# A change to a kernel

A Trainium2 kernel in raw Bass. Each change is traced through the code before it is run; then its result is given, and at the end why.

## The inputs

From the reference program:

~~~python
D_MODEL = 2048
BATCH = 1
SEQ = 512
DEPTH = 2
DEC_BATCH = 8
DEC_SEQ = 1
PAST_LEN = 2048
PAGE_SIZE = 128
N_EVEN = (DEPTH + 1) // 2
N_ODD = DEPTH // 2
BRANCH = D_MODEL // 2
HA = 4
DVA = BRANCH // HA
DKA = DVA // 2
GLA_RANK = 16
GLA_TAU = 16.0
GLA_CHUNK = 64
HB = 4
DVB = BRANCH // HB
DKB = DVB // 2
RET_CHUNK = 128
ROPE_BASE = 10000.0
HC = 8
DC = BRANCH // HC
SB_BLOCK = 128
SB_OFFSET_NEAR = 4.0
SB_OFFSET_FAR = 10.0
DG = 8
DGC = BRANCH // DG
D_CHUNK = 128
RMS_EPS = 1e-6
EVEN_SIZES = (HA * DKA, HA * DKA, HA * DVA, GLA_RANK, HA * DVA, HB * DKB, HB * DKB, HB * DVB, HB * DVB)
ODD_SIZES = (HC * DC, HC * DC, HC * DC, HC * DC, BRANCH, BRANCH, BRANCH)
W_EVEN = HA * DVA + HB * DVB
W_ODD = HC * DC + BRANCH
kernel_name = 'hybrid_gla_retnet_stickbreak_chunkmlp_step'
~~~

The reference program's inputs, by name, type and shape:

~~~text
x_prompt: float32 [1, 512, 2048]
x_sample: float32 [8, 1, 2048]
state_gla: float32 [1, 8, 4, 128, 256]
state_ret: float32 [1, 8, 4, 128, 256]
cache_k: float32 [1, 160, 128, 8, 128]
cache_v: float32 [1, 160, 128, 8, 128]
page_table: int32 [8, 16]
c_prompt: float32 [1, 2048]
c_sample: float32 [8, 2048]
e_norm_g: float32 [1, 2048]
e_w_ada: float32 [1, 2048, 6144]
e_b_ada: float32 [1, 6144]
e_w_in: float32 [1, 2048, 6160]
e_w_a2: float32 [1, 16, 512]
e_b_a: float32 [1, 512]
e_gla_norm_g: float32 [1, 1024]
e_ret_norm_g: float32 [1, 1024]
e_w_out: float32 [1, 2048, 2048]
o_norm_g: float32 [1, 2048]
o_w_ada: float32 [1, 2048, 6144]
o_b_ada: float32 [1, 6144]
o_w_in: float32 [1, 2048, 7168]
o_q_norm_g: float32 [1, 128]
o_k_norm_g: float32 [1, 128]
o_sb_offset: float32 [1, 8]
o_v_norm_g: float32 [1, 1024]
o_w_s: float32 [1, 8, 128, 128]
o_b_s: float32 [1, 8, 128]
o_w_out: float32 [1, 2048, 2048]
~~~

## The kernel

This version passes the check below. Parts that the changes do not touch are left out, as marked.

~~~python
from contextlib import ExitStack
import numpy as np
import concourse.bass as bass
from concourse import mybir
F32 = mybir.dt.float32
F32R = mybir.dt.float32r
I32 = mybir.dt.int32
ALU = mybir.AluOpType
ACT = mybir.ActivationFunctionType
P = 128
D = 2048
KC = D // P
T = 512
# ... lines 14 to 16 left out
NT = T // P
HEADS = 4
# ... lines 19 to 22 left out
HC = 8
# ... lines 24 to 28 left out
SB_OFF = {0: 0, 1: 512, 3: 896, 2: 1024}
SB_ALL = 1280
# ... lines 31 to 55 left out
def constants():
# ... lines 57 to 66 left out
        m, last = to_mid[:, n * CH], upto[:, n * CH + CH - 1]
# ... lines 68 to 74 left out
    pick = np.zeros((P, HC))
    for q in range(4):
        for e in range(2):
            pick[32 * q + 2 * q + e, 4 * e + q] = 1.0
    c["pick"] = pick
# ... lines 80 to 89 left out
    m, last = CH // 2, CH
    sm = np.zeros((HEADS, 32))
    for tile in range(NT):
# ... lines 93 to 97 left out
CHIP = ("ident", "cum_mid", "cum_small", "chunk_mask", "below", "from_key", "upto_t", "swap", "pick", "fold9")
def build(nc, a, o, cst):
    ctx = ExitStack()
    with ctx:
        def sb(name, shape, dt=F32):
            return ctx.enter_context(nc.sbuf_tensor(name, shape, dt))
        sems = {}
        def s(name):
            if name not in sems:
                sems[name] = ctx.enter_context(nc.semaphore(name))
            return sems[name]
# ... lines 109 to 118 left out
        cm = {k: sb("c_" + k, list(cst[k].shape)) for k in CHIP}
        ident = cm["ident"]
        ones = sb("ones", [P, P])
        mod = [sb("mod0", [P, 48, 9]), sb("mod1", [P, 48, 9])]
        cols = sb("cols", [P, 154])
        per_head = sb("per_head", [P, 3, HC])
# ... lines 125 to 127 left out
        def region(n):
            at = used[0]
            used[0] += n
            assert used[0] <= 16600, used[0]
            return arena[:, at:at + n]
        mrow = region(512)
        G = [region(N) for _ in range(6)]
        t0_at = used[0]
        tmp = [region(N) for _ in range(5)]
        base = used[0]
        la = region(NT * T).rearrange("p (t k) -> p t k", t=NT)
# ... lines 139 to 141 left out
        vtok = region(NT * 256).rearrange("p (t d) -> p t d", t=NT)
        ktok = region(NT * P).rearrange("p (t d) -> p t d", t=NT)
        carry = region(8 * 256).rearrange("p (n d) -> p n d", n=8)
        st = region(8 * 256).rearrange("p (n d) -> p n d", n=8)
        S = region(2 * 256).rearrange("p (n d) -> p n d", n=2)
        sdec = region(32)
        lah = region(512).rearrange("p (t k) -> p t k", t=NT)
        sct = region(512).rearrange("p (t k) -> p t k", t=NT)
# ... lines 150 to 152 left out
        def values(i, b):
            if not (isinstance(i, int) and i == 2 * HEADS - 1):
# ... lines 155 to 170 left out
        za = region(SB_ALL)
        ktok1 = region(512).rearrange("p (t d) -> p t d", t=NT)
        vtok1 = region(512).rearrange("p (t d) -> p t d", t=NT)
        vntok = tmp[2][:, 0:T].rearrange("p (t d) -> p t d", t=NT)
        wst = region(P)
# ... lines 176 to 178 left out
        brow = mrow
        qb = region(1024)
# ... lines 181 to 185 left out
        g01, g23, g45 = (arena[:, 512 + 2 * N * n:512 + 2 * N * n + 2 * N] for n in range(3))
        OS = region(64).rearrange("p (h b) -> p h b", h=HC)
        GS = region(64).rearrange("p (h b) -> p h b", h=HC)
        zs = [region(128), mod[0].rearrange("p c n -> p (c n)")[:, 248:376]]
# ... lines 190 to 195 stand in the diff
        ptab = sb("ptab", [1, NB * NPAGE], I32)
        yrow = arena[0:NB, base:base + D]
        yo = [arena[:, base + D + 512 * n:base + D + 512 * n + 512] for n in range(2)]
        pt = [ctx.enter_context(nc.psum_tensor(f"pt{n}", [P, 2, 512], F32)) for n in range(2)]
        m012 = ctx.enter_context(nc.psum_tensor("m012", [P, 1536], F32))
        m3 = ctx.enter_context(nc.psum_tensor("m3", [P, 512], F32))
        M = [m012[:, 512 * n:512 * n + 512] for n in range(3)] + [m3[:, :]]
# ... lines 203 to 221 left out
        def by_turn(i, turns, value):
            if isinstance(i, int):
# ... lines 224 to 228 left out
        def unit(name, i, u):
            sl = slot_of[place(name, i if isinstance(i, int) else 1, u)]
# ... lines 231 to 239 left out
        def before(name, i, u, turns):
# ... lines 241 to 243 left out
            js = [i] if isinstance(i, int) else range(*turns)
# ... lines 245 to 255 left out
        class Chain:
            def __init__(self, eng, name):
                self.eng, self.name, self.base, self.at, self.n = eng, name, 0, 0, 0
            def body(self, i, first, per):
                self.at, self.n = self.base + (i - first) * per, 0
            def end(self, iters, per):
                assert self.n == per, (self.name, self.n)
                self.base += iters * per
                self.at, self.n = self.base, 0
            def __call__(self, ins):
                ins.then_inc(s(self.name), 1)
                self.n += 1
                self.eng.wait_ge(s(self.name), self.at + self.n)
            def straight(self):
                self.base, self.at, self.n = self.base + self.n, self.base + self.n, 0
# ... lines 271 to 274 left out
        def _(sp):
# ... lines 276 to 279 left out
            def load(name, i, u, src, turns):
# ... lines 281 to 287 left out
                sp.dma_start(raw[:, sl, :].rearrange("p (c n) -> p c n", c=src.shape[1]), src)\
                    .then_inc(s(f"raw{sl}"), 16)
            def load_tile(name, i, u, hh, w, col, turns=None):
                load(name, i, u, w[:, 8 * hh:8 * hh + 8, bass.ds(col, P)], turns)
            def load_mod(name, i, u, n, w, col, turns=None):
                load(name, i, u, w[:, 2 * n:2 * n + 2, bass.ds(col, 512)], turns)
# ... lines 294 to 314 left out
            at = 0
            for name, k in (("e_norm_g", 16), ("o_norm_g", 16), ("e_gla_norm_g", 8), ("e_ret_norm_g", 8),
                            ("o_v_norm_g", 8), ("o_q_norm_g", 1), ("o_k_norm_g", 1)):
                first(rowb[at:at + k, :], a[name].rearrange("o (r c) -> (o r) c", c=P))
                at += k
# ... lines 320 to 328 left out
            for n, src in enumerate((a["o_sb_offset"][0, :], a["o_w_s"][0, :, 0, 0], a["o_b_s"][0, :, 0])):
                with nc.allow_non_contiguous_dma(reason="eight scalars"):
                    const(per_head[:, n, :], src.partition_broadcast(P))
# ... lines 332 to 432 left out
        def _(pe):
            def mm(out, lhsT, rhs, start=True, stop=True):
                return pe.matmul(out, lhsT, rhs, start=start, stop=stop, skip_group_check=True)
# ... lines 436 to 443 left out
            def tile_unit(name, i, u, hh, par, stage, mix=None, turn_=None, part=(0, 8), half=None):
                b = unit_ready(name, i, u)
                turn_ = hh if turn_ is None else turn_
                for k in range(*part):
                    c, at = 8 * hh + k, 8 * turn_ + k
                    if stage is not None:
                        pe.wait_ge(s("act_ready"), 16 * stage + at + 1)
# ... lines 451 to 518 left out
            def feature_sum(src, big, small_, done):
                mm(big, ones[:, :], src[:, 0:T])
                mm(small_, ones[:, :], src[:, T:N]).then_inc(s(done), 1)
# ... lines 522 to 541 left out
            def decay_gates():
# ... lines 543 to 545 left out
                for t in range(3):
                    last = mm(M[t], ra_rows[:, P * t:P * t + P], wa2)
# ... lines 548 to 550 left out
                mm(M[0], ra_rows[:, 3 * P:4 * P], wa2)
                for h in range(HEADS):
                    last = mm(M[1][:, 8 * h:8 * h + 8], wa2[:, P * h:P * h + P], ra_rows[:, T:N])
                last.then_inc(s("la_x"), 1)
                yield
            def first0(i, gla):
                pe.wait_ge(s("evac"), i * 6 + (T_L0 + 2))
                if isinstance(i, int) and i == 0:
# ... lines 559 to 562 left out
                for t in range(NT):
# ... lines 564 to 572 left out
                if gla:
                    pe.wait_ge(s("lah"), i + 1)
                    for t in range(NT):
                        mm(M[0][:, P * t:P * t + P], lah[:, t, :], cm["cum_mid"][:, :])
                        last = mm(M[1][:, 6 * t:6 * t + 6], lah[:, t, :], cm["cum_small"][:, :])
                    last.then_inc(s("cum"), 1)
                else:
                    mm(M[0], cm["swap"][:, :], G[2][:, 0:T])
                    mm(M[1], cm["swap"][:, :], G[3][:, 0:T])
                    mm(M[2][:, 0:8], cm["swap"][:, :], G[2][:, T:N])
                    mm(M[2][:, 8:16], cm["swap"][:, :], G[3][:, T:N]).then_inc(s("swapped"), 1)
# ... lines 584 to 587 left out
                for t in range(NT):
                    tr(M[0][:, P * t:P * t + P], G[3][:, P * t:P * t + P])
                for t in range(NT):
                    last = mm(M[2][:, P * t:P * t + P], G[3][:, P * t:P * t + P], G[2][:, P * t:P * t + P])
# ... lines 592 to 595 left out
            def key_values(i, half):
# ... lines 597 to 600 left out
                for n in range(4 * half, 4 * half + 4):
                    r = CH * (n % 2)
                    last = mm(M[n % 2][:, 128 * (n % 4 - n % 2):128 * (n % 4 - n % 2) + 256],
                              ktok[r:r + CH, n // 2, :], vtok[r:r + CH, n // 2, :])
                last.then_inc(s("kv"), 1)
            def rest0(i):
# ... lines 607 to 610 left out
                for e in range(2):
                    for q in range(4):
                        last = mm(M[2][32 * q:32 * q + 32, 256 * e:256 * e + 256], q32, st[:, 2 * q + e, :])
# ... lines 614 to 616 left out
                for t in range(NT):
                    mm(M[t // 2][:, 256 * (t % 2):256 * (t % 2) + 256], sct[:, t, :], vtok[:, t, :],
                       start=(t % 2 == 0), stop=False)
                for n in range(1, NCH):
                    r, t = CH * (n % 2), n // 2
                    last = mm(M[t // 2][r:r + CH, 256 * (t % 2):256 * (t % 2) + 256], G[2][:, CH * n:CH * n + CH],
# ... lines 623 to 628 left out
                for d in range(2):
                    for t in range(NT):
                        tr(M[d][:, P * t:P * t + P], rows[:, t, P * d:P * d + P])
                    for e in range(2):
                        last = mm(M[2][:, 8 * d + 4 * e:8 * d + 4 * e + 4], rows[:, 4 + e, P * d:P * d + P],
                                  cm["pick"][:, 4 * e:4 * e + 4])
# ... lines 635 to 646 left out
            rest = rest0(2 * HEADS - 1)
            l0(2 * HEADS - 1, last_passed(rest0(2 * HEADS - 2), first0(2 * HEADS - 1, False), rest), FINE)
            for u, part in ((0, (0, 4)), (0, (4, 8)), (1, (0, 4)), (1, (4, 8)),
# ... lines 650 to 654 left out
                if u == 0:
                    go_on(rest)
                if u == 1 and part[0] == 0:
                    finish(rest)
# ... lines 659 to 662 left out
            def l1a_mix():
                for n in range(L1A_STEPS):
                    for r in range(4):
                        if n == Q_SUM[r]:
                            pe.wait_ge(s("q_sq"), r + 1)
                            for t in range(2):
                                mm(M[t], ones[:, :], tmp[t][:, 0:T])
                                last = mm(M[2][:, 8 * t:8 * t + 8], ones[:, :], tmp[t][:, T:N])
# ... lines 671 to 675 left out
            mix = l1a_mix()
            for j in range(4):
                walk("l1a", j, L1A_ORDER, j * 4 + T_L1A, T_L1A % 2, stage=2 if j == 0 else None, mix=mix)
            finish(mix)
# ... lines 680 to 686 stand in the diff
                if k == 0:
                    pe.wait_ge(s("s_weight"), i + 1)
                for p in (2 * k, 2 * k + 1):
                    slot = value_slot(p)
                    pe.wait_ge(s(f"page{slot}"), value_loads(i, p) * 16)
                    for q in range(4):
                        last = mm(M[3][32 * q:32 * q + NB, 0:256], wv[:, 8 * p:8 * p + 8],
                                  pages[:, slot, 256 * q:256 * q + 256], start=(p == 0), stop=(p == NPAGE - 1))
                    last.then_inc(s("v_free"), 1)
# ... lines 696 to 708 stand in the diff
                    feature_sum(tmp[4], M[0], M[1][:, 0:8], "vd_ss")
                value_pages(i, 0)
                yield
                pe.wait_ge(s("k_sq"), i + 1)
                if first:
# ... lines 714 to 724 stand in the diff
                pe.wait_ge(s("evac"), i * 5 + (T_L1B + 2))
                pe.wait_ge(s("kn"), i + 1)
                for t in range(NT):
                    tr(M[0][:, P * t:P * t + P], G[0][:, P * t:P * t + P])
# ... lines 729 to 735 left out
                for b in range(NT):
                    mm(m012[:, SB_OFF[b]:SB_OFF[b] + T - P * b], G[0][:, P * b:P * b + P], tmp[1][:, P * b:T])
# ... lines 738 to 742 left out
                yield
                value_pages(i, 5)
                pe.wait_ge(s("rest"), i + 1)
                for b in range(NT):
# ... lines 747 to 755 stand in the diff
                yield
                value_pages(i, 7)
                pe.wait_ge(s("weight"), i + 1)
                for b in range(NT):
# ... lines 760 to 767 stand in the diff
                mix = mix1(i)
                walk("l1b", i, L1B_ORDER, i * 5 + T_L1B, (T_L1B + odd) % 2, mix=mix)
                finish(mix)
            l1b(0, 0)
# ... lines 772 to 775 left out
            def last_pick():
                pick(8)
                yield
            def transposed(j, t):
                pe.wait_ge(s("evac"), j * 2 + (T_OUT1 + t + 1))
                if not (isinstance(j, int) and j == 0):
# ... lines 782 to 784 left out
                for q in range(NT):
# ... lines 786 to 807 left out
        def _(act):
# ... lines 809 to 811 left out
            def hi(name, i, u):
# ... lines 813 to 815 left out
                if not (isinstance(n, int) and n < 2):
                    act.wait_ge(s("pe_tile"), n - 1)
                f(w_hi[:, tile_no(name, i if isinstance(i, int) else 0, u) % 2, :], raw[:, sl, :], ACT.Copy).then_inc(s("split_hi"), 1)
# ... lines 819 to 855 left out
            for t in range(NT):
# ... lines 857 to 893 left out
            def first0(i, gla):
                if gla:
                    f(lah, la[:, :, bass.ds(i * P, P)], ACT.Copy).then_inc(s("lah"), 1)
# ... lines 897 to 900 left out
                if gla:
# ... lines 902 to 905 left out
                    f(small[:, 24:32], sdec[:, bass.ds(i * NB, NB)], ACT.Copy).then_inc(s("decay"), 1)
# ... lines 907 to 910 left out
                f(ktok, M[0].rearrange("p (t d) -> p t d", t=NT), ACT.Copy).then_inc(s("ktok"), 1)
# ... lines 912 to 946 left out
            rest = rest0(2 * HEADS - 1)
# ... lines 948 to 1028 left out
            def mix1(i, odd):
# ... lines 1030 to 1048 left out
                else:
                    act.wait_ge(s("gated"), i)
# ... lines 1051 to 1060 left out
                f(vtok1, M[1].rearrange("p (t d) -> p t d", t=NT), ACT.Copy).then_inc(s("tok_a"), 1)
# ... lines 1062 to 1064 left out
                f(za, za, ACT.Ln, bias=1.0).then_inc(s("z_l"), 1)
# ... lines 1066 to 1082 left out
                f(za, z, ACT.Exp).then_inc(s("w_e"), 1)
# ... lines 1084 to 1102 left out
            act.wait_ge(s("g1_clamp"), HC)
            sigmoid(pair_c).then_inc(s("g1_sig"), 1)
            act.wait_ge(s("pe_tile"), tile_no("out1", 0, 0))
            for c in TAKE1:
                if c == TAKE1[0]:
                    act.wait_ge(s("gated"), HC - 1)
                if c == KC - 1:
                    act.wait_ge(s("gated"), HC)
# ... lines 1111 to 1113 left out
            act.wait_ge(s("kv_out"), 64 * HC)
# ... lines 1115 to 1137 left out
        def _(dve):
            step = Chain(dve, "dve_step")
            tt, ts_, stt, copy = dve.tensor_tensor, dve.tensor_scalar, dve.scalar_tensor_tensor, dve.tensor_copy
# ... lines 1141 to 1154 left out
            def mod_add(group, layer, col, bank):
                dve.wait_ge(s("mod_col"), group + 1)
                tt(mod[layer][:, bass.ds(col, 4), :], bank[:, 0:36].rearrange("p (j n) -> p j n", j=4),
                   cols[:, bass.ds(col + C_BADA[layer], 4)].unsqueeze(2).to_broadcast([P, 4, 9]),
                   ALU.add).then_inc(s("mod_read"), 1)
# ... lines 1160 to 1192 left out
            def norm(k, part):
# ... lines 1194 to 1201 left out
                tt(h4, h4, mod[k][:, cs, 1:9], ALU.add).then_inc(s("ns"), 1)
# ... lines 1203 to 1211 left out
                for c in range(4 * part, 4 * part + 4):
# ... lines 1213 to 1216 left out
                    stt(act_lo[:, c, 0:T], tmp[c % 4][:, 0:T], mod[k][:, c, 0:1],
                        act_hi[:, c, 0:T].bitcast(F32), ALU.add, ALU.subtract).then_inc(s("act_ready"), 1)
            def take(stage, c, at=None):
                dve.wait_ge(s("act_hi"), 16 * stage + (c if at is None else at) + 1)
# ... lines 1221 to 1223 left out
            dve.memset(ones[:, :], 1.0).then_inc(s("ones"), 1)
            dve.memset(M[2], 0.0)
            step(dve.memset(M[3], 0.0))
            dve.wait_ge(s("ones"), 1)
# ... lines 1228 to 1245 left out
            for c in range(KC):
# ... lines 1247 to 1249 left out
                else:
                    dve.wait_ge(s("x_acc"), c)
                    tt(tmp[4], tmp[4], tmp[2 + c % 2], ALU.add).then_inc(s("x_acc" if c < KC - 1 else "x_sq"), 1)
# ... lines 1253 to 1289 left out
            def evac0(i, mixing):
                def evac(k, x):
                    to = L0_TO[k]
# ... lines 1293 to 1304 left out
            def first0(i, gla):
# ... lines 1306 to 1314 left out
                else:
# ... lines 1316 to 1322 left out
                    tt(g23, g23, pair_a, ALU.add).then_inc(s("rotated"), 1)
                    dve.wait_ge(s("rotated"), i + (1 - HEADS))
                copy(q32[:, 0:NB], G[2][:, T:N])
                tt(G[2][:, 0:T], G[2][:, 0:T], up, ALU.mult)
                tt(G[3][:, 0:T], G[3][:, 0:T], down, ALU.mult).then_inc(s("qk"), 1)
                yield
                dve.wait_ge(s("st_in"), i * 16 + 16)
                step(tt(st, st, small[:, 24:32].unsqueeze(2).to_broadcast([P, NB, 256]), ALU.mult))
                yield
                dve.wait_ge(s("sc"), i + 1)
                stt(sct, M[2].rearrange("p (t k) -> p t k", t=NT), BIG,
                    cm["chunk_mask"][:, :].unsqueeze(1).to_broadcast([P, NT, P]), ALU.min, ALU.mult)\
                    .then_inc(s("sct"), 1)
                dve.wait_ge(s("vb_in"), 16 * 2 * HEADS + 32 if isinstance(i, int) and i == 2 * HEADS - 1
                            else i * 16 + 16)
                for b in range(NB):
                    stt(st[:, b, :], values(i, b), G[3][:, T + b:T + b + 1], st[:, b, :], ALU.mult, ALU.add)\
# ... lines 1340 to 1343 left out
            def state_steps(i, half):
                dve.wait_ge(s("kv"), i * 2 + (half + 1))
                for n in range(4 * half, 4 * half + 4):
                    at = 6 * (n // 2) + n % 2
                    kv = M[n % 2][:, 128 * (n % 4 - n % 2):128 * (n % 4 - n % 2) + 256]
                    if n == 0:
                        ts_(S[:, 0, :], kv, small[:, at + 4:at + 5], None, ALU.mult).then_inc(s("s_step"), 1)
                    else:
                        step(ts_(tmp[4][:, 0:256], kv, small[:, at + 4:at + 5], None, ALU.mult))
                        if n >= 2:
                            dve.wait_ge(s("carry"), i * 7 + (n - 1))
                        elif n == 1 and not (isinstance(i, int) and i == 0):
                            dve.wait_ge(s("s_out"), i * 16)
                        stt(S[:, n % 2, :], S[:, (n - 1) % 2, :], small[:, at + 2:at + 3], tmp[4][:, 0:256],
                            ALU.mult, ALU.add).then_inc(s("s_step"), 1)
                        dve.wait_ge(s("s_step"), i * 8 + (n + 1))
            def rest0(i):
                state_steps(i, 1)
                yield
                def squares(ts):
                    for t in ts:
                        sq = vtok[:, t, :] if t < 4 else pair_c[:, 256 * (t - 4):256 * (t - 3)]
                        last = dve.tensor_tensor_reduce(sq, rows[:, t, :], rows[:, t, :], 1.0, 0.0,
                                                        ALU.mult, ALU.add, rs[:, t:t + 1])
# ... lines 1368 to 1376 left out
                tt(rows, rows, rs.unsqueeze(2).to_broadcast([P, 6, 256]), ALU.mult).then_inc(s("o_n"), 1)
                yield
                dve.wait_ge(s("g_sig"), i + 1)
                tt(g45, g45, pair_c, ALU.mult).then_inc(s("g_done"), 1)
# ... lines 1381 to 1383 left out
                for d in range(2):
                    to = wide[:, bass.ds(i * 2 + d, 1), :].rearrange("p c n -> p (c n)")
                    by = cols[:, bass.ds(i * 2 + (C_MIX + d), 1)]
                    stt(to[:, T:N].rearrange("p (q e) -> p e q", e=2),
                        M[2][:, 8 * d:8 * d + 8].rearrange("p (e q) -> p e q", e=2), by,
                        G[4 + d][:, T:N].rearrange("p (q e) -> p e q", e=2), ALU.mult, ALU.mult)
                    stt(to[:, 0:T], M[d], by, G[4 + d][:, 0:T], ALU.mult, ALU.mult).then_inc(s("mixed"), 1)
# ... lines 1391 to 1400 left out
            with dve.Fori(2, HEADS) as i:
                step.body(i, 2, 8)
                l0(i, passed(rest0(i - 1), first0(i, True)), True, True)
            step.end(HEADS - 2, 8)
            l0(HEADS, passed(rest0(HEADS - 1), first0(HEADS, False)), True, False)
            step.straight()
            with dve.Fori(HEADS + 1, 2 * HEADS - 1) as i:
                step.body(i, HEADS + 1, 10)
                l0(i, passed(rest0(i - 1), first0(i, False)), True, False)
            step.end(HEADS - 2, 10)
            rest = rest0(2 * HEADS - 1)
            l0(2 * HEADS - 1, last_passed(rest0(2 * HEADS - 2), first0(2 * HEADS - 1, False), rest), True, False,
               (0, 1), FINE)
            step.straight()
            def residual(l, x, j, t, y):
# ... lines 1416 to 1418 left out
                gate = mod[l][:, bass.ds(j * 2 + (32 + t), 1), :].rearrange("p c n -> p (c n)")
                stt(y[:, 0:T], yt[:, 0:T], gate[:, 0:1], G[t][:, 0:T], ALU.mult, ALU.add)
                step(tt(yt[:, T:N], yt[:, T:N], gate[:, 1:9], ALU.mult))
                return tt(y[:, T:N], yt[:, T:N], G[t][:, T:N], ALU.add)
            def add_squares(j, t, first=False, last=False):
# ... lines 1424 to 1426 left out
                else:
                    dve.wait_ge(s("y_acc"), j * 2 + t)
                    tt(tmp[4], tmp[4], tmp[2 + t], ALU.add).then_inc(s("x_sq" if last else "y_acc"), 1)
# ... lines 1430 to 1437 left out
            def evac_out0(j):
                def evac(k, x):
                    dve.wait_ge(s("evac"), j * 2 + (T_OUT0 + k))
                    return residual(0, x, j, k, wide[:, bass.ds(j * 2 + k, 1), :].rearrange("p c n -> p (c n)"))
# ... lines 1442 to 1451 left out
            go_on(rest)
# ... lines 1453 to 1458 left out
            finish(rest)
# ... lines 1460 to 1468 left out
            with dve.Fori(1, 8) as j:
                step.body(j, 1, 4)
                out0(j)
            step.end(7, 4)
# ... lines 1473 to 1478 left out
            step.straight()
            def gelu_arg(y, x):
                step(ts_(y, y, 0.044715, 1.0, ALU.mult, ALU.add))
                step(stt(y, y, GELU, x, ALU.mult, ALU.mult))
# ... lines 1483 to 1489 stand in the diff
                    kpage = pages[:, slot, P * h:P * h + P]
                    last = dve.tensor_tensor_reduce(kpage, kpage, qb[:, P * h:P * h + P], 1.0, 0.0,
                                                    ALU.mult, ALU.add, to[:, 8 * p + h:8 * p + h + 1])
                last.then_inc(s("k_free"), 1)
            def key_pages(b, k, to):
                for p in (2 * k, 2 * k + 1):
                    key_page(b, p, to)
            def pair(r):
                return g23 if r % 2 else g01
            def value_gate(r, k):
# ... lines 1500 to 1503 left out
                if k == 1:
                    dve.wait_ge(s("vd_sig"), r + 1)
                    tt(g, g, pair_b, ALU.mult).then_inc(s("vd_g"), 1)
                    dve.wait_ge(s("vd_g"), r + 1)
                    step(copy(wide[:, 2 * r + 8:2 * r + 10, :].rearrange("p c n -> p (c n)"), g))
                if k == 3:
                    dve.wait_ge(s("vd_g2"), r + 1)
                    step(tt(tmp[4], tmp[4], tmp[2], ALU.add))
                    tt(tmp[4], tmp[4], tmp[3], ALU.add).then_inc(s("vd_sq"), 1)
                    dve.wait_ge(s("vd_sq"), r + 1)
            def l1a_mix():
                for n in range(L1A_STEPS):
# ... lines 1516 to 1523 left out
                    if n == Q_SUM[3] + 1:
                        copy(qcol.rearrange("p (b h) -> p h b", b=NB), wide[:, 0:HC, T:N]).then_inc(s("q_col"), 1)
# ... lines 1526 to 1534 left out
            def masks(x):
                for off in (0, 512, 896, 1024):
                    last = tt(x[:, off:off + P], x[:, off:off + P], cm["below"][:, :], ALU.mult)
                return last
            def rows_kept(n):
                dve.wait_ge(s("v_free"), n * 16)
                copy(orow, M[3][:, 0:256]).then_inc(s("orow"), 1)
# ... lines 1542 to 1548 stand in the diff
                tt(G[2], G[2], tmp[3], ALU.mult)
                step(tt(G[3], G[3], tmp[4], ALU.mult))
                step(tt(G[4], G[4], G[3], ALU.mult))
                step(ts_(tmp[2][:, T:N], tmp[2][:, T:N], per_head[:, 1, bass.ds(hd, 1)],
                         per_head[:, 2, bass.ds(hd, 1)], ALU.mult, ALU.add))
                to = wide[:, bass.ds(hd + 8, 1), :].rearrange("p c n -> p (c n)")
# ... lines 1555 to 1561 stand in the diff
                first = isinstance(i, int) and i == 0
                zi, zn = zs[odd], zs[1 - odd]
                def keys(at):
                    if at in KEYS_AT and not last:
                        key_pages(i + 1, KEYS_AT.index(at), zn)
                def v_normed():
                    stt(tmp[2], wide[:, bass.ds(i + 8, 1), :].rearrange("p c n -> p (c n)"),
                        cols[:, bass.ds(i + C_VN, 1)], G[5], ALU.mult, ALU.mult).then_inc(s("vn"), 1)
                zv = zi.rearrange("p (g h) -> p g h", h=HC)
                dve.wait_ge(s("k_free"), i * 16 + 16)
                step(stt(zv, zv, SCALE, per_head[:, 0:1, :].to_broadcast([P, NPAGE, HC]), ALU.mult, ALU.add))
                stt(zsa, zi, -1.0, zi, ALU.mult, ALU.max).then_inc(s("zs_abs"), 1)
                if first:
                    value_gate(3, 1)
# ... lines 1576 to 1583 stand in the diff
                tt(later[:, 0:112], zsa[:, 8:120], zsa[:, 16:128], ALU.add)
                step(copy(later[:, 112:120], zsa[:, 120:128]))
                for d in (2, 4):
                    step(tt(later[:, 0:120 - 8 * d], later[:, 0:120 - 8 * d], later[:, 8 * d:120], ALU.add))
                tt(later[:, 0:56], later[:, 0:56], later[:, 64:120], ALU.add).then_inc(s("s_later"), 1)
                keys(1)
                yield
                dve.wait_ge(s("s_sum"), i + 1)
                tt(zi, zi, M[3][:, 256:384], ALU.subtract).then_inc(s("s_lw"), 1)
                if first:
                    value_gate(3, 3)
                else:
                    gate(i)
# ... lines 1597 to 1602 stand in the diff
                yield
                if first:
                    dve.wait_ge(s("rv"), 1)
                    v_normed()
                else:
# ... lines 1608 to 1610 left out
                tt(wst, M[2][:, 0:P], cm["upto_t"][:, :], ALU.mult)
# ... lines 1612 to 1614 left out
                keys(4)
                yield
                dve.wait_ge(s("p1"), i + 1)
                copy(vntok, M[2].rearrange("p (t d) -> p t d", t=NT)).then_inc(s("tok_v"), 1)
                keys(5)
                yield
                dve.wait_ge(s("z"), i + 1)
                step(ts_(z, m012[:, 0:SB_ALL], SCALE, per_head[:, 0, bass.ds(i, 1)], ALU.mult, ALU.add))
                step(masks(z))
# ... lines 1624 to 1633 stand in the diff
                gelu_arg(tmp[0], G[4]).then_inc(s("u_u"), 1)
                yield
                dve.wait_ge(s("between"), i + 1)
                tt(z, z, m012[:, 0:SB_ALL], ALU.subtract).then_inc(s("lw"), 1)
                keys(9)
                dve.wait_ge(s("w_e"), i + 1)
                masks(za).then_inc(s("weight"), 1)
                yield
                dve.wait_ge(s("u_sig"), i + 1)
                tt(G[4], G[4], tmp[0], ALU.mult)
# ... lines 1644 to 1646 left out
                keys(10)
                yield
            def l1b(i, odd, last=False):
                mix = mix1(i, odd, last)
                walk("l1b", i, L1B_ORDER, None, mix=mix)
                finish(mix)
# ... lines 1653 to 1662 stand in the diff
            for n, c in enumerate(TAKE1):
                if n == 4:
                    gate(HC)
                if c == 0:
                    rows_picked(8)
                    dve.wait_ge(s("mixed1"), HC)
                    tt(wide[:, 0:HC, T:N], OS, GS, ALU.mult).then_inc(s("mixed1_all"), 1)
                take(3, c, n)
            step.straight()
            def row(j, t):
                dve.wait_ge(s("y1_t"), j * 2 + (t + 1))
                copy(yrow[:, bass.ds(j * 256 + P * t, P)], M[2 + t][0:NB, 0:P]).then_inc(s("ys"), 1)
# ... lines 1675 to 1693 left out
            with dve.Fori(1, 7) as j:
                step.body(j, 1, 4)
                out1(j)
            step.end(6, 4)
            out1(7, ahead=())
            row(7, 1)
        def layer1_pages(pool):
# ... lines 1701 to 1704 left out
            def key_page(b, p):
                first = isinstance(b, int) and b == 0
                page = pool.value_load(ptab[0:1, bass.ds(b * NPAGE + p, 1)], min_val=0, max_val=NPOOL - 1)
                if p >= 2 or not first:
                    pool.wait_ge(s("k_free"), b * 16 + (p - 1))
                    pool.sem_inc(s("pool_waited"), 1)
                pool.dma_start(pages[:, key_slot(p), :], ck[bass.ds(page, 1)].rearrange("n s d -> (n s) d"))\
                    .then_inc(s(f"page{key_slot(p)}"), 16)
            def queries(b):
                pool.dma_start(qb, q_dram[bass.ds(b, 1), :].rearrange("b n -> (b n)").partition_broadcast(P))\
                    .then_inc(s("qb"), 16)
            def head_weights(h):
                if not (isinstance(h, int) and h == 0):
# ... lines 1718 to 1738 stand in the diff
            pool.wait_ge(s("xt_a"), KC)
            pool.wait_ge(s("xt_s"), KC)
            with pool.Fori(1, 9) as g:
                pool.wait_ge(s("split_lo"), g + 2)
                pool.sem_inc(s("pool_waited"), 1)
                pool.dma_start(xt_dram[:, bass.ds(g * 2 - 2, 2), :], wide[:, bass.ds(g * 2 - 2, 2), :])\
# ... lines 1745 to 1747 left out
            def mix0(i, gla, states):
                if not (isinstance(i, int) and i == 0):
                    pool.wait_ge(s("st_out"), i * 16)
                    pool.sem_inc(s("pool_waited"), 1)
                    pool.wait_ge(s("os"), i)
                pool.dma_start(st[:, :, :], a[states][0, :, bass.ds(i if gla else i - HEADS, 1)]
                               .rearrange("b h k v -> k b (h v)")).then_inc(s("st_in"), 16)
                if not gla:
                    pool.wait_ge(s("mixed"), i * 2)
                    pool.sem_inc(s("pool_waited"), 1)
                    pool.dma_start(decays, a["ret"][bass.ds(i - HEADS, 1)].rearrange("h p n -> p (h n)"))\
                        .then_inc(s("ret_in"), 16)
                pool.wait_ge(s("srow0"), i + 1)
                pool.sem_inc(s("pool_waited"), 1)
                pool.dma_start(v_dram, srow0).then_inc(s("v_out"), 16)
                pool.wait_ge(s("v_out"), i * 16 + 16)
                pool.sem_inc(s("pool_waited"), 1)
                v_row = v_dram.rearrange("b n -> (b n)")
                pieces = ((0, 4), (4, 7), (7, 8)) if isinstance(i, int) and i == 2 * HEADS - 1 else ((0, 8),)
                for b0, b1 in pieces:
                    to, n = values(i, b0), 256 * (b1 - b0)
                    pool.dma_start(bass.AP(to.tensor, to.offset, [list(to.ap[0]), [1, n]]),
                                   v_row[256 * b0:256 * b1].partition_broadcast(P)).then_inc(s("vb_in"), 16)
                for n in range(1, NCH):
                    pool.wait_ge(s("s_step"), i * 8 + n)
                    pool.sem_inc(s("pool_waited"), 1)
# ... lines 1774 to 1777 left out
                pool.sem_inc(s("pool_waited"), 1)
                kind = "gla" if gla else "ret"
                h = i if gla else i - HEADS
                pool.dma_start(a[kind + "_prompt_out"][0, 0, bass.ds(h, 1)].rearrange("h k v -> k (h v)"),
                               S[:, 1, :]).then_inc(s("s_out"), 16)
                pool.wait_ge(s("st_step"), i * 8 + 8)
                pool.sem_inc(s("pool_waited"), 1)
                pool.dma_start(a[kind + "_sample_out"][0, :, bass.ds(h, 1)].rearrange("b h k v -> k b (h v)"),
# ... lines 1786 to 1795 left out
            with pool.Fori(0, 8) as j:
                for t in range(2):
                    pool.wait_ge(s("evac"), j * 2 + (T_OUT0 + t - 1))
                    pool.sem_inc(s("pool_waited"), 1)
                    pool.dma_start(G[t], xt_dram[:, bass.ds(j * 2 + t, 1), :].rearrange("p c n -> p (c n)"))\
# ... lines 1801 to 1805 left out
            def fetch_x(j, t):
                pool.wait_ge(s("evac"), j * 2 + (T_OUT1 + t - 1))
                pool.sem_inc(s("pool_waited"), 1)
                pool.dma_start(G[t], x1_dram[:, bass.ds(j * 2 + t, 1), :].rearrange("p c n -> p (c n)"))\
                    .then_inc(s(f"xj{t}"), 16)
            def store_y(j, t):
                pool.wait_ge(s("yo"), j * 2 + (t + 1))
                pool.sem_inc(s("pool_waited"), 1)
                pool.dma_start(a["y_prompt_out"][0].rearrange("(q p) n -> p q n", p=P)
                               [:, :, bass.ds(j * 256 + P * t, P)],
                               yo[t].rearrange("p (q n) -> p q n", q=NT)).then_inc(s(f"y_out{t}"), 16)
# ... lines 1817 to 1832 left out
_INS = ["x_prompt", "x_sample", "state_gla", "state_ret", "cache_k", "cache_v", "page_table",
        "c_prompt", "c_sample", "e_norm_g", "e_w_ada", "e_b_ada", "e_w_in", "e_w_a2", "e_b_a",
        "e_gla_norm_g", "e_ret_norm_g", "e_w_out", "o_norm_g", "o_w_ada", "o_b_ada", "o_w_in",
        "o_q_norm_g", "o_k_norm_g", "o_sb_offset", "o_v_norm_g", "o_w_s", "o_b_s", "o_w_out"]
_OUTS = [("y_prompt", (1, T, D)), ("y_sample", (NB, 1, D)),
         ("gla_prompt", (1, 1, HEADS, P, 256)), ("gla_sample", (1, NB, HEADS, P, 256)),
         ("ret_prompt", (1, 1, HEADS, P, 256)), ("ret_sample", (1, NB, HEADS, P, 256)),
         ("k_prompt", (1, 1, T, HC, P)), ("v_prompt", (1, 1, T, HC, P)),
         ("k_sample", (1, NB, 1, HC, P)), ("v_sample", (1, NB, 1, HC, P)), ("chunk_v", (1, NB, 1, BR))]
def kernel(**inputs):
# ... lines 1843 to 1847 left out
    for name in _INS:
        x = np.ascontiguousarray(inputs[name])
        arrays["in_" + name] = x
        a[name] = nc.dram_tensor("in_" + name, x.shape, mybir.dt.from_np(x.dtype), kind="ExternalInput").ap()
    c_aps = {}
    for name, x in cst.items():
        arrays["const_" + name] = x
        c_aps[name] = nc.dram_tensor("const_" + name, x.shape, F32, kind="ExternalInput").ap()
    a["ret"], a["rope"] = c_aps["ret"], c_aps["rope"]
    for name, shape in _OUTS:
        a[name + "_out"] = nc.dram_tensor("out_" + name, shape, F32, kind="ExternalOutput").ap()
# ... lines 1859 to 1861 left out
~~~

## The check

Each version is built for the chip and then run in the instruction-level simulator with its race detector on. The run must end, and the outputs must be finite and agree with the reference within bounds. A version can fail by a data race, a semaphore race, a deadlock, NaN or inf, wrong values, a read of memory that it has not written, or a refusal by the build. The simulator fills memory that was never written with NaN and refuses most reads of bytes that still belong to an earlier tile.

## Change 1, to the kernel above

~~~diff
--- before.py
+++ after.py
@@ -190,6 +190,7 @@
         zsa = region(128)
         qcol, qrow = za[:, 0:64], za[0:64, 64:64 + P]
         orow = z[:, 0:256]
+        above = tmp[1][:, 0:384]
         eps = sb("eps", [P, 1])
         vla = carry.rearrange("p n d -> p (n d)")
         sda = S[:, 0, 0:32]
@@ -680,7 +681,7 @@
             def pick(n):
                 pe.wait_ge(s("orow"), n)
                 for e in range(2):
-                    last = mm(M[3][:, 384 + 4 * e:388 + 4 * e], orow[:, P * e:P * e + P],
+                    last = mm(M[2][:, 384 + 4 * e:388 + 4 * e], orow[:, P * e:P * e + P],
                               cm["pick"][:, 4 * e:4 * e + 4])
                 last.then_inc(s("picked"), 1)
             def value_pages(i, k):
@@ -696,13 +697,13 @@
             def mix1(i):
                 first = isinstance(i, int) and i == 0
                 yield
-                if not first:
-                    pick(i)
                 yield
                 pe.wait_ge(s("s_rest"), i + 1)
                 mm(M[3][:, 256:384], cm["from_key"][:, :], zsa, start=True, stop=False)
                 pe.wait_ge(s("s_later"), i + 1)
                 mm(M[3][:, 256:376], ones[:, :], later, start=False, stop=True).then_inc(s("s_sum"), 1)
+                if not first:
+                    pick(i)
                 yield
                 if first:
                     pe.wait_ge(s("vd_sq"), 4)
@@ -714,11 +715,11 @@
                     pe.wait_ge(s("rv"), 1)
                 else:
                     pe.wait_ge(s("gated"), i)
-                pe.wait_ge(s("ws_in"), i * 32 + 32)
+                pe.wait_ge(s("ws_in"), i * 16 + 16)
                 mm(M[0], ones[:, :], tmp[0][:, 0:T])
                 mm(M[1][:, 0:8], ones[:, :], tmp[0][:, T:N])
+                pe.wait_ge(s("vn"), i + 1)
                 tr(M[2][:, 0:P], ws)
-                pe.wait_ge(s("vn"), i + 1)
                 tr(M[2][0:NB, P:2 * P], tmp[2][:, T:N]).then_inc(s("p0"), 1)
                 value_pages(i, 1)
                 yield
@@ -747,9 +748,9 @@
                     off = SB_OFF[b]
                     last = mm(m012[:, off:off + T - P * b], cm["from_key"][:, :], za[:, off:off + T - P * b],
                               start=True, stop=(b == 3))
-                    for l in range(b + 1, NT):
-                        last = mm(m012[:, off + P * (l - b):off + T - P * b], ones[:, :],
-                                  za[:, SB_OFF[l]:SB_OFF[l] + T - P * l], start=False, stop=(l == 3))
+                    for at, x in (((P, za[:, 512:640]), (2 * P, above[:, 128:384])),
+                                  ((P, za[:, 1024:1152]), (2 * P, above[:, 0:128])), ((P, za[:, 896:1024]),), ())[b]:
+                        last = mm(m012[:, off + at:off + at + x.shape[1]], ones[:, :], x, start=False, stop=True)
                 last.then_inc(s("between"), 1)
                 yield
                 value_pages(i, 6)
@@ -760,8 +761,7 @@
                     mm(M[0][:, P * b:T], vtok1[:, b, :], za[:, SB_OFF[b]:SB_OFF[b] + T - P * b],
                        start=(b == 0), stop=(b == 3))
                 for t in range(NT):
-                    mm(M[1][:, P * t:P * t + P], vntok[:, t, :], wst, start=True, stop=False)
-                    last = mm(M[1][:, P * t:P * t + P], ones[0:1, :], brow[0:1, 0:P], start=False, stop=True)
+                    last = mm(M[1][:, P * t:P * t + P], vntok[:, t, :], wst)
                 last.then_inc(s("oc"), 1)
                 yield
             def l1b(i, odd):
@@ -1483,7 +1483,7 @@
                 return ts_(y, y, -40.0, None, ALU.max)
             def key_page(b, p, to):
                 if p == 0:
-                    dve.wait_ge(s("qb"), b * 16 + 16)
+                    dve.wait_ge(s("qb"), 16 if isinstance(b, int) and b == 0 else b * 32)
                 slot = key_slot(p)
                 dve.wait_ge(s(f"page{slot}"), b * 128 + 16 * (p // 2 + 1))
                 for h in range(HC):
@@ -1542,7 +1542,7 @@
             def rows_picked(n):
                 dve.wait_ge(s("picked"), n)
                 copy(OS[:, :, bass.ds(n - 1, 1)].rearrange("p (q e) b -> p e (q b)", e=2),
-                     M[3][:, 384:384 + HC].rearrange("p (e q) -> p e q", e=2)).then_inc(s("mixed1"), 1)
+                     M[2][:, 384:384 + HC].rearrange("p (e q) -> p e q", e=2)).then_inc(s("mixed1"), 1)
             def gate(n):
                 hd = n - 1
                 dve.wait_ge(s("g1_sig"), n)
@@ -1555,7 +1555,10 @@
                 copy(GS[:, bass.ds(hd, 1), :].rearrange("p c n -> p (c n)"), G[2][:, T:N])
                 tt(to[:, T:N], G[4][:, T:N], tmp[2][:, T:N], ALU.mult)
                 dve.wait_ge(s("oc"), n)
-                tt(to[:, 0:T], G[4][:, 0:T], M[1], ALU.mult)
+                dve.wait_ge(s("qb"), 32 * HC if isinstance(n, int) and n == HC else n * 32 + 16)
+                step(tt(tmp[3][:, 0:T].rearrange("p (t k) -> p t k", t=NT), M[1].rearrange("p (t k) -> p t k", t=NT),
+                        brow[:, 0:P].unsqueeze(1).to_broadcast([P, NT, P]), ALU.add))
+                tt(to[:, 0:T], G[4][:, 0:T], tmp[3][:, 0:T], ALU.mult)
                 tt(wide[:, bass.ds(hd, 1), 0:T].rearrange("p c n -> p (c n)"), G[2][:, 0:T], M[0], ALU.mult)\
                     .then_inc(s("gated"), 1)
             def mix1(i, odd, last=False):
@@ -1576,8 +1579,6 @@
                 else:
                     rows_kept(i)
                 yield
-                if not first:
-                    rows_picked(i)
                 dve.wait_ge(s("zs_l"), i + 1)
                 stt(zsa, zi, 0.0, zsa, ALU.max, ALU.add).then_inc(s("s_rest"), 1)
                 dve.wait_ge(s("s_rest"), i + 1)
@@ -1597,6 +1598,7 @@
                 yield
                 copy(tmp[1], wide[:, bass.ds(i, 1), :].rearrange("p c n -> p (c n)"))
                 if not first:
+                    rows_picked(i)
                     dve.wait_ge(s("gated"), i)
                     v_normed()
                 keys(3)
@@ -1624,10 +1626,13 @@
                 stt(za, z, -1.0, z, ALU.mult, ALU.max).then_inc(s("z_abs"), 1)
                 copy(srow[0:NB, 0:2 * P], M[2][0:NB, 256:512]).then_inc(s("srow"), 1)
                 yield
-                keys(7)
                 dve.wait_ge(s("z_l"), i + 1)
                 step(stt(za, z, 0.0, za, ALU.max, ALU.add))
-                masks(za).then_inc(s("rest"), 1)
+                step(masks(za))
+                tt(above[:, 128:256], za[:, 640:768], za[:, 1024:1152], ALU.add)
+                step(tt(above[:, 0:128], za[:, 1152:1280], za[:, 896:1024], ALU.add))
+                tt(above[:, 256:384], za[:, 768:896], above[:, 0:128], ALU.add).then_inc(s("rest"), 1)
+                keys(7)
                 yield
                 keys(8)
                 dve.wait_ge(s("u_x2"), i + 1)
@@ -1653,10 +1658,10 @@
             l1b(0, 0)
             step.straight()
             with dve.Fori(0, 3) as n:
-                step.body(n, 0, 24)
+                step.body(n, 0, 30)
                 l1b(n * 2 + 1, 1)
                 l1b(n * 2 + 2, 0)
-            step.end(3, 24)
+            step.end(3, 30)
             l1b(7, 1, True)
             rows_kept(8)
             dve.wait_ge(s("pe_tile"), tile_no("out1", 0, 0))
@@ -1718,21 +1723,36 @@
                     pool.wait_ge(s("oc"), h)
                     pool.sem_inc(s("pool_waited"), 1)
                 pool.dma_start(ws, a["o_w_s"][0, bass.ds(h, 1)].rearrange("g t s -> t (g s)")).then_inc(s("ws_in"), 16)
-                pool.dma_start(brow[0:1, 0:P], a["o_b_s"][0, bass.ds(h, 1)]).then_inc(s("ws_in"), 16)
+            def head_bias(h):
+                if not (isinstance(h, int) and h == 0):
+                    pool.wait_ge(s("gated"), h)
+                    pool.sem_inc(s("pool_waited"), 1)
+                if not (isinstance(h, int) and h == HC - 1):
+                    pool.wait_ge(s("qb"), h * 32 + 32)
+                    pool.sem_inc(s("pool_waited"), 1)
+                pool.dma_start(brow[:, 0:P], a["o_b_s"][0, bass.ds(h, 1), :].rearrange("b n -> (b n)")
+                               .partition_broadcast(P)).then_inc(s("qb"), 16)
             def sample_keys(b):
                 for p in range(NPAGE):
                     key_page(b, p)
                     if p == 1:
                         if isinstance(b, int) and b == 0:
                             pool.wait_ge(s("q_out"), 16)
+                        if not (isinstance(b, int) and b < 2):
+                            pool.wait_ge(s("qb"), b * 32 - 16)
+                            pool.sem_inc(s("pool_waited"), 1)
                         queries(b)
                         if not (isinstance(b, int) and b == 0):
                             head_weights(b - 1)
+                    if p == 3 and not (isinstance(b, int) and b == 0):
+                        head_bias(b - 1)
             sample_keys(0)
             sample_keys(1)
             with pool.Fori(2, NB) as b:
                 sample_keys(b)
             head_weights(HC - 1)
+            pool.wait_ge(s("qb"), 32 * HC - 16)
+            head_bias(HC - 1)
         @block.gpsimd
         def _(pool):
             pool.dma_start(ptab[:, :], a["page_table"].rearrange("(o b) p -> o (b p)", o=1)).then_inc(s("ptab"), 16)
~~~

### Trace

1. Hunks in order.
 - `above = tmp[1][:, 0:384]` is a new alias.
 - `pick` moves from `M[3]` to `M[2]` columns 384:392.
 - In PE `mix1`, `pick(i)` goes behind the `s_sum` matmuls.
 - The `ws_in` target becomes 16 per head, and the `vn` wait goes ahead of the `ws` transpose.
 - The `between` sums use `above`.
 - The bias matmul leaves the `oc` group.
 - `key_page` waits `qb` at 16 or `b * 32`.
 - `rows_picked` reads `M[2]`.
 - `gate` waits `qb`, then adds `brow` to `M[1]` into `tmp[3]`.
 - `rows_picked(i)` moves to slot 3.
 - DVE builds `above`, and `keys(7)` moves after it.
 - The chain length goes from 24 to 30.
 - Pool gets `head_bias`, counted on `qb`.

2. `pick` in bank `M[2]`. Could PE collide with a DVE read of that bank? Before it, PE waits `s_later` at i+1. DVE queues that increment after iteration i-1's `tt(z, z, m012...)`, which read `M[2]`, and DVE is strict FIFO. After it, `rows_picked(i)` reads `M[2]` once `picked` reaches i. The next printed PE write to that bank is `tr(M[2][:, 0:P], ws)`, now behind `pe.wait_ge(s("vn"), i + 1)`. For i>0, DVE issues `rows_picked(i)`, waits `gated`, then runs `v_normed()`, which increments `vn`. The moved wait therefore covers the read. The matmuls between them write `M[0]`, `M[1]` and `M[3]`.

3. Operand life of `orow = z[:, 0:256]`. `pick` reads it later than before. `z` is next overwritten by `ts_(z, m012...)` after `z` reaches i+1, which PE raises after `pick`; MATMULs complete in program order. The read is over by then.

4. Bank `M[3]` without the old `orow` wait. Can `mm(M[3][:, 256:384], ...)` meet the `rows_kept(i)` copy? PE waits `s_rest` at i+1, and DVE issues that instruction behind `rows_kept(i)`. The start flag there clears bits of the bank, but the previous value group is finished and copied, and `value_pages(i, 0)` comes afterwards with its own start at p=0. It also waits for `s_weight`, whose inputs follow the `s_lw` read. No open group is lost.

5. Last pick. `pick(8)` writes `M[2]` after `orow` 8, and `rows_picked(8)` reads it inside the `TAKE1` loop. Transposes of `out1` wait for `evac` at `T_OUT1 + t + 1`, which DVE reaches only after that loop. If they write `M[2]`, the wait orders them.

6. Counts on `qb`. Queries 0 give 16 and queries 1 give 32. Bias 0 waits 32 and gives 48. For b=2: the wait is 48, queries give 64, bias 1 waits 64 and gives 80. For b=7: the wait is 208, queries give 224, bias 6 gives 240. The tail waits 240 and bias 7 gives 256. DVE keys wait 16, 32, 64, ..., 224. Gates wait 48, 80, ..., 240, and 256 for n=8. Can two DMAs be in flight together on this semaphore, the hazard the Trainium skill's DMA page names? Queries 1 have no `qb` wait, but `key_page(1, 1)` waits `k_free` 16, which DVE raises after seeing `qb` 16. Every other one is preceded by a wait for the full total, so no partial increment can stand in for another.

7. Does that wait chain close a cycle? In iteration i, Pool's `head_bias(i)` sits after page 3 of sample i+1 and waits `gated` i. DVE reaches `gate(i)` in slot 2. Before it the only printed call is `keys(1)`; if that index is in `KEYS_AT`, as first entry it takes pages 0 and 1. Page 3 needs `k_free` 16(i+1)+2, satisfied by those two. So pages 4 and up are wanted only after the gate. `KEYS_AT` is left out, but the printed calls are 1, 3, 4, 5, 7, 8, 9, 10, which is eight calls for sixteen pages. `gate(i)` itself wants bias i-1, issued while sample i was being consumed in iteration i-1. For i=1, bias 0 has no `gated` wait. For n=8, bias 7 wants `gated` 7 from iteration 7. There is no cycle.

8. `brow` reuse. Bias h overwrites columns 0:128 after `gated` h, which DVE raises behind the add that read it. Queries b overwrite `qb` after `k_free` 16b. Widening from partition 0 to all 128 touches `mrow` in the other partitions; whether `srow` or another row lives there stands in lines left out. The layer modulation rows named by `mrow` belong to earlier work, and the DMA goes out only after two pages of sample 1 are consumed in `l1b(0)`. The printed lines show no conflict.

9. The bias value. Formerly `ones[0:1]` times `brow[0:1]` added `brow[col]` to every partition in each block t. Now `brow[:, 0:P].unsqueeze(1)` over [128, 4, 128] adds the same. The add has one PSUM input, `M[1]`, and one SBUF input, which is legal. `tmp[3]` was already used by `tt(G[2], G[2], tmp[3])`, with `step` waits between, and the sum is stepped before the product. ACT waits `gated` i in `mix1`. The source broadcast has the same form as `queries`.

10. `above`. The blocks of `za` are key 0 at 0:512, key 1 at 512:896, key 3 at 896:1024, key 2 at 1024:1280. For key 0: query 1 needs 512:640; query 2 needs 640:768 plus 1024:1152, which is `above[128:256]`; query 3 needs 768:896 plus 1152:1280 plus 896:1024, which is `above[256:384]`. Key 1: query 2 takes 1024:1152, query 3 takes `above[0:128]`. Key 2: query 3 takes 896:1024. All match, with widths 128 and 256. The third add reads a stepped result, and the masks are stepped first.

11. Flags. Key 1 and key 3 share bank 1; key 3's start comes after key 1's group ends, and key 3 has no additions. Additions land on bits set by each key's first matmul. Stop has no effect on the bits, and `mm` skips the group check.

12. Life of `tmp[1]`. The score matmuls read it before `z`, which DVE has waited on. PE reads `above` before `between`, which DVE waits on before the next `copy(tmp[1], ...)`. Hidden ACT lines could use `tmp[1]`; nothing printed does.

13. Chain and `ws_in`. Each `l1b` adds one step in `gate` and two around `above`; two per body give 24 + 6 = 30. `ws_in` now has one DMA per head, reaching 16(i+1). The old two-DMA total was 32 per head, so the new target agrees.

14. Forecast: no fault is found in the printed lines. The riskiest access is the DVE read of `M[2]` 384:392 next to PE transposes in that bank, closed by the moved `pe.wait_ge(s("vn"), i + 1)`. What remains is hidden sharing of `mrow` or `tmp[1]`. A pass is expected.

Verdict before the run: it passes the check (chance of passing: 82 in 100).

### Result

The version passed the check. It also gave the right result on a Trainium2 chip.

## Why change 1 passed

A near version failed with a data race:

~~~text
PsumBankConflict: PSUM bank conflict (core 0): PE WRITE(m012) and the earlier DVE READ(m012) both use PSUM bank 6, partitions 0-31, and nothing orders them: the earlier instruction is DVE instruction #1598 and engine PE is only synchronized with DVE instructions through #1595.
Prior Instruction I-16061 : DVE TensorCopy out=[dt.float32@arena_set:R[DVE_tmp_16066][[16600, 128], [8, 2], [16, 4]]] in=[dt.float32@m012_set+1408:[[1536, 128], [1, 8]]]  update:S[mixed1]++1
[cut]
~~~

From that version to this one:

~~~diff
--- before.py
+++ after.py
@@ -719,6 +719,6 @@
                 mm(M[0], ones[:, :], tmp[0][:, 0:T])
                 mm(M[1][:, 0:8], ones[:, :], tmp[0][:, T:N])
+                pe.wait_ge(s("vn"), i + 1)
                 tr(M[2][:, 0:P], ws)
-                pe.wait_ge(s("vn"), i + 1)
                 tr(M[2][0:NB, P:2 * P], tmp[2][:, T:N]).then_inc(s("p0"), 1)
                 value_pages(i, 1)
~~~

The change moves the picked rows from `M[3]` to `M[2]`. `pick` writes `M[2]` columns 384:392, and `rows_picked` copies them out on DVE with `mixed1`. PE's next printed write to that bank is `tr(M[2][:, 0:P], ws)`, at columns the copy does not read. PSUM is guarded by bank and quadrant, though, as the Trainium skill's PSUM page states, so disjoint columns do not help.

For later heads DVE issues `rows_picked(i)`, waits for `gated`, then runs `v_normed()`, which raises `vn`. DVE runs in order, so `pe.wait_ge(s("vn"), i + 1)` in front of the transpose puts the copy first.

The near version had that wait after the `ws` transpose. Its message names a DVE TensorCopy reading `m012_set+1408` with `mixed1` as its update; 1408 is 1024 + 384, the picked columns of `M[2]`. PE was synchronized only through DVE #1595, and the copy is #1598. The PE write is named only as `m012`; given the one moved line, it is likely the `ws` transpose.

The trace in hindsight. The forecast was right. Step 2 decided it: it put the `ws` transpose behind `vn` and the copy ahead of `vn` on DVE, and step 14 named that same access as the riskiest. Steps 3, 4, 5, 7, 8 and 12 leaned partly on left-out lines: where `z` is raised, the path to `s_weight`, the `out1` transposes, `KEYS_AT`, the other users of `mrow`, and ACT's use of `tmp[1]`. The pass shows no fault there in the checked run, and the reported chip run gave the right result; the lines themselves stay unseen.

To carry over. When a small result moves into a PSUM bank that another engine also reads, find the next matmul or transpose writing any column of that bank and check that a wait in front of that first write covers the read.
